# A change to a kernel

A Trainium2 kernel in raw Bass. Each change is traced through the code before it is run; then its result is given, and at the end why.

## The inputs

From the reference program:

~~~python
D_MODEL = 1024
BATCH = 1
SEQ = 1024
DEPTH = 1
CHUNK = 64
HEAD_DIM = 64
EPS = 1e-6
ROPE_THETA = 10000.0
A_HEADS = 4
A_LEFT_CHUNKS = 8
A_BAND = (A_LEFT_CHUNKS + 1) * CHUNK
REL_CLIP = 128
B_HEADS = 4
IDX_HEADS = 4
IDX_DIM = 64
TOPK_MAX = 256
Q_BLOCK = 128
C_WIDTH = 512
C_BLOCKS = 8
C_BLOCK_DIM = C_WIDTH // C_BLOCKS
C_CONV = 4
LRU_C = 8.0
N_BRANCH = 3
A_WIDTH = A_HEADS * HEAD_DIM
B_WIDTH = B_HEADS * HEAD_DIM
MIX_WIDTH = A_WIDTH + B_WIDTH + C_WIDTH
D_FF = -(-8 * D_MODEL // (3 * 256)) * 256
IN_SPLITS = (A_WIDTH, A_WIDTH, A_WIDTH,
             B_WIDTH, B_WIDTH, B_WIDTH,
             IDX_HEADS * IDX_DIM, IDX_DIM, IDX_HEADS,
             C_WIDTH, C_WIDTH,
             N_BRANCH * D_MODEL)
D_IN = sum(IN_SPLITS)
DEPTH_2 = 2
GRID_W = 64
CTX_LEN = 256
NEG = -1e30
ROPE_DIM = 64
A_HEADS_2 = 8
A_KV_HEADS = 2
A_HEAD_DIM = ROPE_DIM
A_WINDOW = 128
B_HEAD_DIM = ROPE_DIM
C_HEADS = 4
C_Q_RANK = 256
C_KV_RANK = 128
C_NOPE_DIM = 128
C_ROPE_DIM = ROPE_DIM
def setup_inputs(seed=0):
    out = dict(first_inputs(seed))
    for name, value in second_inputs(seed + 1).items():
        if name != "x":
            out[name + "_2"] = value
    return out
def setup_inputs(seed=0):
    import zlib
    import numpy as np
    out = dict(_drawn_inputs(seed))
    spreads = {}
    factors = {'g_mix': 4.74,
     'qk_gain_a': 8.0,
     'rel_bias': 8.0,
     'qk_gain_b': 8.0,
     'g_idx_k': 8.0,
     'conv_b': 2.806,
     'lru_ba': 8.0,
     'lru_bx': 8.0,
     'b_gate': 8.0,
     'g_ffn': 3.933,
     'ev_norm_g_2': 8.0,
     'ev_b_ada_2': 3.501,
     'ev_a_sink_2': 8.0,
     'ev_b_lambda_2': 8.0,
     'ev_b_subln_g_2': 8.0,
     'od_norm_g_2': 8.0,
     'od_b_ada_2': 5.267,
     'od_c_q_norm_g_2': 8.0,
     'od_c_kv_norm_g_2': 8.0,
     'od_d_rpb_2': 64.0,
     'final_norm_g_2': 9.018}
    for name, (base, spread) in spreads.items():
        noise = np.random.default_rng([zlib.crc32(name.encode()), seed]).standard_normal(out[name].shape)
        drawn = base * np.exp(spread * noise) if base else spread * noise
        out[name] = jnp.asarray(drawn.astype(out[name].dtype))
    for name, factor in factors.items():
        out[name] = (out[name] * factor).astype(out[name].dtype)
    return out
~~~

## The kernel

This version passes the check below. Parts that the changes do not touch are left out, as marked.

~~~python
import numpy as np
import concourse.bass as bass
from concourse import mybir
F = mybir.dt.float32
R = mybir.dt.float32r
ACT = mybir.ActivationFunctionType
ALU = mybir.AluOpType
AX = mybir.AxisListType
P = 128
T = 1024
TC = 1280
EPS = 1e-6
# ... lines 13 to 16 left out
CH1 = [(0, 512), (512, 512)]
CH2 = [(0, 512), (512, 512), (1024, 256)]
def weight_tiles():
    tiles = [("iq0", 8, 128), ("iq1", 8, 128), ("ikw", 8, 68)]
# ... lines 21 to 29 left out
            tiles += [(f"{pairs[n + 1][0]}{s}{pairs[n + 1][1]}", 8, 128) for s in "qk"]
# ... lines 31 to 33 left out
    f0 = 0
# ... lines 35 to 42 left out
    tiles += [("fk0", 8, 128), ("fv0", 8, 128)]
# ... lines 44 to 62 left out
    at, out = 0, {}
# ... lines 64 to 74 left out
    at, out = 0, {}
# ... lines 76 to 79 left out
class Signal:
    def __init__(self, nc, name, by=1):
        self.sem, self.by, self.count = nc.alloc_semaphore(name), by, 0
        self.known, self.table = {}, {}
# ... lines 84 to 86 left out
    def __init__(self, name, e, fences):
        self.name, self.e, self.n, self.fences = name, e, 0, fences
        self.seen, self.newest = {}, None
    def says(self, signal, key):
        signal.count += signal.by
        if signal.by == 1:
            self.n += 1
            who, n = self.name, self.n
            self.newest = (signal, key)
        else:
            who, n = signal, signal.count
        signal.table[key] = (signal.count, who, n, dict(self.seen))
        return signal.sem, signal.by
    def wait_ge(self, signal, key):
        if key not in signal.known:
            assert not self.e.real, key
            return
        count, who, n, past = signal.known[key]
        if self.seen.get(who, 0) >= n:
            return
        if self.e.real:
            self.e.engine.wait_ge(signal.sem, count)
        for x, m in past.items():
            if self.seen.get(x, 0) < m:
                self.seen[x] = m
        self.seen[who] = n
# ... lines 113 to 118 left out
class Chip:
    def __init__(self, engine=None):
        self.engine, self.real = engine or self, engine is not None
# ... lines 122 to 126 left out
class Memory:
    def __init__(self, nc):
        self.nc, self.at, self.n, self.marks = nc, (nc.sbuf_base + 63) // 64 * 64, 0, []
    def __call__(self, shape, dt=F):
# ... lines 131 to 142 left out
        self.at = self.marks.pop()
    def over(self, at):
        self.marks.append(self.at)
        self.at = at
        return _Over(self)
class _Over:
    def __init__(self, mem):
        self.mem = mem
# ... lines 151 to 153 left out
        self.mem.at = self.mem.marks.pop()
class Step:
    def __init__(self, kind, **what):
        self.kind = kind
# ... lines 158 to 164 stand in the diff
MOVES, GATE_STORES, RING = 12, 4, 6
class Signals:
# ... lines 167 to 173 stand in the diff
         self.lo_g, self.cos, self.pad, self.scaled, self.colmask, self.outg) = self.all
        self.move = [Signal(nc, f"move{n}", 16) for n in range(MOVES)]
        self.gate_store = [Signal(nc, f"gate_store{n}", 16) for n in range(GATE_STORES)]
        self.raw = [Signal(nc, f"raw{n}", 16) for n in range(2)]
        self.ring = [Signal(nc, f"ring{n}", 16) for n in range(RING)]
        self.out = Signal(nc, "out", 16)
        self.all += self.move + self.gate_store + self.raw + self.ring + [self.out]
# ... lines 181 to 183 left out
class Plan:
    def __init__(self, nc, S):
        self.nc, self.S, self.steps, self.n = nc, S, [], 0
        self.PS = nc.alloc_psum_tensor("PS", [P, 4096], F)
        self.bank_free = [[] for _ in range(8)]
        self.turns = self.fill_turns = self.moves = self.gate_stores = 0
        self.moved = [None] * MOVES
        self.gates_moved = [None] * GATE_STORES
        self.pending = []
    def id(self):
        self.n += 1
        return self.n
    def add(self, kind, **what):
        self.steps.append(Step(kind, **what))
    def bank(self, b):
        return self.PS[:, 512 * b:512 * b + 512]
    def take(self, banks=None):
# ... lines 201 to 207 left out
    def move(self, out, in_, after=(), on="pool"):
        n = self.id()
        if on == "act":
            slot = self.gate_stores % GATE_STORES
            self.gate_stores += 1
            signal, before = self.S.gate_store[slot], self.gates_moved[slot]
            self.gates_moved[slot] = (signal, n)
        else:
            slot = self.moves % MOVES
            self.moves += 1
            signal, before = self.S.move[slot], self.moved[slot]
            self.moved[slot] = (signal, n)
        self.add("move", on=on, out=out, in_=in_, after=list(after), before=before, signal=signal, n=n)
        self.pending.append((signal, n))
        return (signal, n)
# ... lines 223 to 225 left out
class Fill:
    def __init__(self, jobs, steps):
        self.jobs, self.left, self.done = jobs, steps, 0
    def pull(self, n):
        for _ in range(n):
            if next(self.jobs, self) is self:
                self.left = 0
                return
            self.left, self.done = max(0, self.left - 1), self.done + 1
    def drain(self):
        for _ in self.jobs:
            pass
        self.left = 0
class Keys:
    def __init__(self, hi, lo, p0, p1, a):
        self.hi, self.lo, self.p0, self.p1, self.a = hi, lo, p0, p1, a
    def __call__(self, n):
        return self.hi[self.p0:self.p1, self.a:self.a + n], self.lo[self.p0:self.p1, self.a:self.a + n]
    def after(self, n):
        return Keys(self.hi, self.lo, self.p0, self.p1, self.a + n)
def pair(hi, lo, p0, p1, a, n):
    return hi[p0:p1, a:a + n], lo[p0:p1, a:a + n]
# ... lines 248 to 254 stand in the diff
        self.E = [mem([P, width]) for _ in range(4 + second)]
        self.second = second
        self.sums = [mem([P, 8]) for _ in range(4 + second)]
        self.pth = [mem([P, 512], R) for _ in range(2)]
        self.ptl = [mem([P, 512], R) for _ in range(2)]
        ne = len(self.E)
        self.e_free = [[] for _ in range(ne)]
        self.e_unread = [False] * ne
# ... lines 263 to 284 stand in the diff
        while self.e_unread[e]:
            self.step()
        f["e"], f["free"] = e, list(self.e_free[e])
        E, sums = self.E[e], self.sums[e]
        f["E"], f["sums"] = E, sums
        f["pad_at"] = [E[:, c:c + 128] for c in f.get("pads", ())]
        base = self.s_at[f["s"]]
        f["softs"] = []
# ... lines 293 to 299 stand in the diff
    def soft3(self, f):
        E = f["E"]
        if "first" in f:
            f0 = f["first"]
            f["from_first"] = f0["ready"]
            f0["ready"] = [(self.S.norm, f["n"])]
            self.e_free[f["e"]] = [(self.S.norm, f["n"])]
        elif f.get("lam"):
            f["ready"] = [(self.S.scaled, f["n"])]
        else:
            spans = []
            for _, n, e0, _ in f["pieces"]:
                if spans and spans[-1][1] == e0:
                    spans[-1][1] = e0 + n
                else:
                    spans.append([e0, e0 + n])
            f["spans"] = [E[:, c0:c1] for c0, c1 in spans]
            f["ready"] = [(self.S.norm, f["n"])] + [(self.S.pad, f["n"])] * bool(f["pad_at"])
        self.p.add("soft3", f=f)
    def queue(self, u):
        fr = [f for f in u["fronts"] if "first" not in f]
# ... lines 321 to 345 left out
        def multiply(g, r):
            last = g == len(groups) - 1
            self.p.add("pv", u=un, g=g, free=self.p.bank_free[ob] if g == 0 else [], last=last, O=O,
                       terms=[(vh, vl, self.pth[r][:, 256 * i:256 * i + 256], self.ptl[r][:, 256 * i:256 * i + 256])
# ... lines 350 to 362 left out
    def step(self):
        self.todo.pop(0)()
    def run(self, units, ready, fill=None, head=0, tail=None, rest=None):
        self.start()
        one = len(self.s_at) == 1
# ... lines 368 to 370 left out
        late = None
        for nu, u in enumerate(units):
            fr = u["fronts"]
            left = 0
            for i, f in enumerate(fr):
                f["n"] = self.p.id()
                pieces = self.qk(f)
                free = self.s_free[f["s"]]
                if i == 0:
                    left = (1 if one else len(pieces)) * (len(fr) - 1)
                for a, (o, terms) in enumerate(pieces):
                    end = a == len(pieces) - 1
                    self.p.add("qk", n=f["n"], out=o, terms=terms, free=free if a == 0 else [], end=end)
                    if end:
# ... lines 385 to 387 left out
                        late = (u, f)
# ... lines 389 to 414 left out
        if fill:
            fill.drain()
        if tail:
            tail((self.S.qk, late[1]["n"]))
        while self.todo:
            if rest:
                rest.pull(-(-rest.left // (len(self.todo) + 1)))
            self.step()
        self.behind()
        if rest:
            rest.drain()
# ... lines 426 to 431 stand in the diff
        if f is u["fronts"][-1]:
            while self.todo:
                self.step()
            self.queue(u)
class Crossed:
    def __init__(self, p, mem, ring, o_banks, fill_banks, np=2):
        self.p, self.S, self.PS = p, p.S, p.PS
        self.ring, self.o_banks, self.fill_banks = ring, o_banks, fill_banks
        self.P = [mem([P, 2, 512]) for _ in range(np)]
        self.h = [mem([P, 2, 512], R) for _ in range(2)]
        self.l = [mem([P, 2, 512], R) for _ in range(2)]
        self.scratch = mem([P, 3, 512])
        self.U, self.L, self.G = (self.scratch[:, i, :] for i in range(3))
        self.p_free, self.h_free = [[] for _ in self.P], [[], []]
        self.u_free = []
        self.nr = self.nx = 0
        self.later = []
        self.last_pv = None
    def start(self):
        self.ring_free = [[t for b in pair_ for t in self.p.bank_free[b]] for pair_ in self.ring]
# ... lines 452 to 459 left out
    def peak(self, products, reduces, after, m_free):
        r, at, free = self.next_ring()
        n = self.p.id()
        parts, ops = [], []
        for two in zip(*products):
# ... lines 465 to 473 left out
    def tops(self, mm, m, after, m_free, mw=None, mc=None, sinks=(), sink=None, p_=None, ph=None, pl=None):
        r, at, free = self.next_ring()
        n = self.p.id()
        S = self.S
# ... lines 478 to 486 left out
        r, at, free = self.next_ring()
        n = self.p.id()
        passes = []
# ... lines 490 to 498 left out
        for c, w, L, X in masks:
            for h in range(2):
                passes.append((self.PS[:, at[h] + c:at[h] + c + w], L[h], X[h]))
        passes = [(o, L, X, i < 2, i >= len(passes) - 2) for i, (o, L, X) in enumerate(passes)]
# ... lines 503 to 507 left out
        before = self.h_free[j]
# ... lines 509 to 517 left out
    def gather(self, x, q0, values, first, last, after, extra=None):
        lead, rest = [], []
# ... lines 520 to 529 left out
        free = [t for b in self.o_banks for t in self.p.bank_free[b]] if first else []
        self.p.add("gather", x=x["n"], lead=lead, rest=rest, free=free, after=list(after))
        self.last_pv = (self.S.pv, ("x", x["n"]))
    def settle(self, w, gate=None, gate_there=(), y=None, y_free=(), then=None):
# ... lines 534 to 536 left out
        U, L, G = self.U[:, 0:w], self.L[:, 0:w], self.G[:, 0:w]
# ... lines 538 to 557 left out
    def run(self, chunks, keys, queries, ext, sm, values, after, v_after, fill=None, extra=None, settled=None, hook=None, end=None):
        total = sum(len(steps) for _, _, steps in chunks)
        first_pv = list(v_after)
        behind = []
# ... lines 562 to 569 left out
        for q0, w, steps in chunks:
# ... lines 571 to 594 left out
def schedule(nc, S, w, vec_d, cst_d, tab_d, xT, ctxT, biasA, biasD, lruw, out):
    W_AT, _ = weight_offsets()
# ... lines 597 to 599 left out
    mem = Memory(nc)
    PS, bank, bank_free, take, move = p.PS, p.bank, p.bank_free, p.take, p.move
# ... lines 602 to 615 left out
    tabs = mem([P, 2, T])
# ... lines 617 to 660 left out
        _, kt, m = order[i]
# ... lines 662 to 672 left out
    def linear_steps(name, rhs, chunks, evac, rows=P, banks=None):
        get, kt, release, split_w = w_get(name)
        for n, (t0, tn) in enumerate(chunks):
# ... lines 676 to 688 left out
        for _ in linear_steps(*args, **kw):
# ... lines 690 to 693 left out
    def split(hi, lo, src, after=()):
# ... lines 695 to 698 left out
        def __init__(self, rs, sq):
            self.rs, self.sq = rs, sq
            self.free, self.n, self.t = [[] for _ in sq], 0, {}
        def add(self, c, x, tn, after=()):
            r = self.rs[c][:, 0:tn]
            n = p.id()
            if c not in self.t:
                p.add("square", n=n, x=x, q=r, r=None, after=list(after))
                self.t[c] = [(S.square, n)]
                return
            i = self.n % len(self.sq)
            self.n += 1
            p.add("square", n=n, x=x, q=self.sq[i][:, 0:tn], r=r, after=list(after) + self.free[i], before=self.t[c])
            self.t[c] = self.free[i] = [(S.sumsq, n)]
    def norm_bufs(ns, nr, nt, pieces=None):
        pieces = pieces or [mem([P, 512]) for _ in range(ns + nr + nt)]
# ... lines 715 to 722 left out
        bank_free[b] = [(S.root, n)]
        return (S.recip, n)
    def norm_split(src, kt, ones, chunks, g, shift, ready, hi, lo, bufs, sums=None):
# ... lines 726 to 732 left out
        for c, (t0, tn) in enumerate(chunks):
# ... lines 734 to 738 left out
        for c, (t0, tn) in enumerate(chunks):
# ... lines 740 to 764 left out
    def post(items, bufs, between=None, after=()):
# ... lines 766 to 813 left out
        for _ in token_major_steps(z, tiles, parts_, z_events, None, out_t):
# ... lines 815 to 817 left out
        for k0 in range(0, tiles, 4):
# ... lines 819 to 829 left out
        free = [[] for _ in bufs]
# ... lines 831 to 865 left out
    def weave(main, side, every):
        for n, _ in enumerate(main):
            yield
            if n % every == every - 1:
                next(side, None)
        yield from side
    def y_store(j, yt, n, after=()):
# ... lines 873 to 876 left out
        X = mem([P, 8, T])
# ... lines 878 to 885 left out
    for c, (t0, tn) in enumerate(CH1):
# ... lines 887 to 1068 left out
                def steps():
                    if n_ab:
                        yield from value_steps(at.fill_banks)
                        yield from token_major_steps(zv, 8, [(vh, vl, 0, 0, 128)], ev["v"], at.fill_banks, [])
                    for k_, j_ in nxt:
                        sw = "swap32" if k_ == "b" else None
                        yield from qk_job("q", zq, k_, j_, at.fill_banks)
                        yield from weave(qk_job("k", zk, k_, j_, at.fill_banks),
                                         post_steps([(zq, CH1, g2[k_][:, :], sw, ev["q"] + [t_g[k_]])],
                                                    pieces, at.pt_banks, done), 2)
                        yield from post_steps([(zk, CH1, vc(f"{k_}k_g"), sw, ev["k"] + done)], pieces, at.pt_banks, done)
                def tail(scored):
                    if nxt == [("a", 1)]:
                        bias_t[:] = [move(bias[:, :, :], biasA[:, 2:4, :], [(S.max, (units[-1]["fronts"][-1]["n"], 0))])]
                    if nxt:
                        ready[:] = split(kh[:, :], kl[:, :], zk[:, :], done + [scored])
                        ready.extend(split(qh[:, :], ql[:, :], zq[:, :], done + [scored]))
# ... lines 1086 to 1111 left out
                                      "keys": [(128 * (y - lo), vh[:, y, :], vl[:, y, :]) for y in tiles],
# ... lines 1113 to 1153 left out
        X = mem([P, 8, TC])
# ... lines 1155 to 1160 left out
        def add_to(d, sums=None):
# ... lines 1162 to 1177 left out
        sums = Squares(bufs[1], bufs[0])
# ... lines 1179 to 1181 left out
        sums = Squares(bufs[1], bufs[0])
# ... lines 1183 to 1185 left out
        f0 = 0
# ... lines 1187 to 1217 left out
        mod, gs = mods["ev"]
# ... lines 1219 to 1221 left out
        for on in ("act", "dve", "pool"):
            p.add("ready", on=on, after=events)
    with mem:
        at = Crossed(p, mem, [(0, 1), (2, 3)], (4, 5), [6, 7])
        kh, kl = mem([P, TC], R), mem([P, TC], R)
# ... lines 1227 to 1229 left out
        zq, zg = mem([P, TC]), mem([P, TC])
# ... lines 1231 to 1238 left out
        zs = at.scratch[:, 0:2, :].rearrange("p a c -> p (a c)")
# ... lines 1240 to 1255 left out
        ek_t, steps = z_linear("ek", zk)
        for _ in steps:
            pass
        eq_t, steps = z_linear("eq0", zq, 0.125)
        for _ in steps:
            pass
        ev_t, steps = z_linear("ev", zg)
        for n, _ in enumerate(steps):
# ... lines 1264 to 1315 left out
        chunks = [(q0, w, [(seg, masked(seg)) for seg in steps]) for q0, w, steps in window_steps]
        z_free, q_done = list(tok_t), []
        ext_free = []
        for j in range(4):
# ... lines 1320 to 1330 left out
            for b in range(10):
                if b < 8:
                    first, end = max(0, b - 1), min(8, b + 2)
# ... lines 1334 to 1350 left out
            fill.drain()
# ... lines 1352 to 1377 left out
        fq_events = q_done
        p.fence()
    with mem:
        inner_at = mem.at
        mem([P, 11136])
        z_at = mem.at
        assert z_at == zq_at
# ... lines 1385 to 1401 stand in the diff
            yield from linear_steps(name, h_rhs, chunks, e_, banks=banks)
            gate_done[:] = e_.events
        def parts_of(nxt, after):
# ... lines 1405 to 1422 stand in the diff
            def load_steps():
                free = [list(ready), list(ready)]
                for k in range(7):
                    z = (zk, zv)[k % 2]
                    t = move(z[:, :], y_d[k], free[k % 2] + stored + [(S.lin, ("eg7", 2))])
# ... lines 1428 to 1431 left out
            def finish_steps(h, free, banks):
                p.add("gsilu", n=h, z=zg[:, :], after=gate_done)
                for c, (t0, tn) in enumerate(CH2):
                    yc, r = yt[:, t0:t0 + tn], zq[:, t0:t0 + tn]
                    n = p.id()
                    p.add("square", n=n, x=yc, q=r, r=None, after=list(free))
                    yield
                    b = take(banks)
                    m = mean(bank(b)[:, 0:tn], cc("o128"), r, [(S.square, n)], b)
                    t = root(r, bank(b)[:, 0:tn], b, m)
# ... lines 1442 to 1447 stand in the diff
            for h in range(4):
                nxt = {s: f"f{s}{h + 1}" for s in "qkv"} if h < 3 else {}
                done = []
                def steps():
                    if h:
# ... lines 1453 to 1460 stand in the diff
                def tail(scored):
                    if h < 3:
                        ready[:] = parts_of("qk", done + [scored])
                units = []
                for b0 in range(0, 10, 2):
                    n, k0 = (TC, 0) if b0 < 8 else (256, T)
                    fronts = []
# ... lines 1468 to 1475 stand in the diff
                    units.append({"fronts": fronts,
# ... lines 1477 to 1485 stand in the diff
            p.fence()
    with mem:
        X = mem([P, 8, TC])
# ... lines 1489 to 1492 left out
        def add_gated(d, sums=None):
# ... lines 1494 to 1501 left out
        sums = Squares(bufs[1], bufs[0])
# ... lines 1503 to 1505 left out
        mod, gs = mods["od"]
        h_ready = modulated("od", bufs, sums)
        x_done = [t_store] + [t for x in h_ready.values() for t in x]
    with mem:
# ... lines 1510 to 1512 left out
        at = Attention(p, mem, [[0, 1], [2, 3]], [4, 5], [6], [7], T)
        zq, zk, zv, zg, yt = mem([P, T]), mem([P, TC]), mem([P, TC]), mem([P, T]), mem([P, T])
        qh, ql = mem([P, T], R), mem([P, T], R)
        kh, kl = mem([P, TC], R), mem([P, TC], R)
        CHO = {"q": CH1, "k": CH2, "v": CH2}
        for _ in next_steps(CHO, {s: f"d{s}0" for s in "qkv"}, None):
# ... lines 1519 to 1535 left out
        ready = parts_of("qk", ev["q"] + ev["k"])
# ... lines 1537 to 1540 left out
            def steps():
                yield from token_major_steps(zv, 10, [(vh, vl, 0, 0, 128)], ev["v"], at.fill_banks, [])
                yield from next_steps(CHO, nxt, at.fill_banks)
# ... lines 1544 to 1546 left out
            def tail(scored):
                if j < 3:
                    ready[:] = parts_of("qk", ev["q"] + ev["k"] + [scored])
                    bias_inner(j + 1, bias_t + [(S.max, (scored[1], 1))])
# ... lines 1551 to 1567 left out
                            "pieces": [(s0, n, 128 * (first - tiles[0]), bias), (s0 + n, 256, 768, None)],
# ... lines 1569 to 1682 left out
        late = [(mem([P, T], R), mem([P, T], R)) for _ in range(4)]
        X = mem([P, 8, T])
# ... lines 1685 to 1697 left out
        sums = Squares(rs, sq)
# ... lines 1699 to 1704 left out
        for c, (t0, tn) in enumerate(CH1):
# ... lines 1706 to 1713 left out
    pe.e.engine.matmul(o, L[0], X[0], start=start, stop=False)
    pe.e.engine.matmul(o, L[0], X[1], start=False, stop=False)
    return pe.e.engine.matmul(o, L[1], X[0], start=False, stop=stop)
def tensor_program(pe, p):
    S, e, PS, ident = p.S, pe.e.engine, p.PS, p.ident
    for s in p.steps:
# ... lines 1720 to 1745 left out
        elif s.kind == "rotate":
# ... lines 1747 to 1750 left out
            e.matmul(s["o"], s["swap"], s["z"], start=True, stop=True).then_inc(*pe.says(S.swap, s["n"]))
        elif s.kind == "tok":
# ... lines 1753 to 1758 left out
            m.then_inc(*pe.says(S.tok, s["n"]))
        elif s.kind == "wi":
# ... lines 1761 to 1766 left out
            m.then_inc(*pe.says(S.idx, "wi"))
        elif s.kind == "index":
# ... lines 1769 to 1772 left out
            m.then_inc(*pe.says(S.idx, s["n"]))
        elif s.kind == "mod":
# ... lines 1775 to 1778 left out
            m.then_inc(*pe.says(S.mod, (s["of"], s["m"])))
        elif s.kind == "lrugate":
# ... lines 1781 to 1784 left out
            e.matmul(s["o"], s["L"], s["X"], start=True, stop=True).then_inc(*pe.says(S.lrum, s["n"]))
        elif s.kind == "qk":
            for ev in s["free"]:
                pe.wait_ge(*ev)
            for x, (q, k) in enumerate(s["terms"]):
# ... lines 1790 to 1795 stand in the diff
            for ev in s["free"]:
                pe.wait_ge(*ev)
            for i, x in enumerate(s["blocks"]):
                m = e.transpose(PS[:, s["out"] + 128 * i:s["out"] + 128 * i + 128], x, ident)
            m.then_inc(*pe.says(S.turn, (s["u"], s["g"])))
        elif s.kind == "pv":
# ... lines 1802 to 1811 left out
            m.then_inc(*pe.says(S.pv, (s["u"], g)))
        elif s.kind == "peak":
# ... lines 1814 to 1817 left out
            last = len(s["parts"]) - 2
            for i, (o, q, k) in enumerate(s["parts"]):
                m = e.matmul(o, q, k, start=True, stop=True)
                if i >= last:
                    m.then_inc(*pe.says(S.peak, (s["n"], i - last)))
        elif s.kind == "tops":
# ... lines 1824 to 1826 left out
            e.transpose(s["o"], s["mm"], ident).then_inc(*pe.says(S.peak, (s["n"], "turned")))
        elif s.kind == "cross":
# ... lines 1829 to 1832 left out
            last = len(s["passes"]) - 2
            for i, (o, L, X, start, stop) in enumerate(s["passes"]):
                m = e.matmul(o, L, X, start=start, stop=stop)
                if i >= last:
                    m.then_inc(*pe.says(S.cross, (s["n"], i - last)))
# ... lines 1838 to 1850 left out
    S, e = p.S, act.e.engine
# ... lines 1852 to 2021 left out
def vector_program(dve, p):
    S, e = p.S, dve.e.engine
    for s in p.steps:
# ... lines 2025 to 2195 left out
            e.tensor_tensor(s["mod"], s["o"], s["b"], ALU.add).then_inc(*dve.says(S.lru, ("mods", kind)))
# ... lines 2197 to 2218 left out
        elif s.kind == "merge":
            key = s["key"]
# ... lines 2221 to 2226 left out
            else:
                if s["i"] == 2:
                    dve.wait_ge(S.merge, ((key[0], key[1], 1), "sum"))
                e.tensor_tensor(s["t"], s["o"], s["gate"], ALU.mult).then_inc(*dve.says(S.merge, (key, "x")))
                dve.wait_ge(S.merge, (key, "x"))
                e.tensor_tensor(s["mg"], s["mg"], s["t"], ALU.add).then_inc(*dve.says(S.merge, (key, "sum")))
# ... lines 2233 to 2246 left out
        elif s.kind == "soft1":
            f = s["f"]
            sums, scale, n, softs = f["sums"], f.get("scale", 1.0), f["n"], f["softs"]
            bound = sums[:, 0:1]
            alone = len(softs) == 1 and softs[0][2] is None and scale == 1.0
            first = "most" if "sink" in f else "bound"
            dve.wait_ge(S.qk, n)
            for ev in f["free"]:
                dve.wait_ge(*ev)
            for a, (src, d, bias) in enumerate(softs):
                if bias is None:
                    e.tensor_reduce(bound if alone else sums[:, 1 + a:2 + a], src, AX.X, ALU.max,
                                    negate=alone).then_inc(*dve.says(S.max, (n, first if alone else a)))
# ... lines 2260 to 2262 left out
            if not alone:
                dve.wait_ge(S.max, (n, len(softs) - 1))
                if len(softs) == 2:
                    e.tensor_scalar(bound, sums[:, 1:2], sums[:, 2:3], -scale, ALU.max, ALU.mult).then_inc(*dve.says(S.max, (n, first)))
                else:
                    e.tensor_scalar(bound, sums[:, 1:2], -scale, None, ALU.mult).then_inc(*dve.says(S.max, (n, first)))
            if "sink" in f:
# ... lines 2270 to 2275 stand in the diff
            rs, total = sums[:, 6:7], sums[:, 3:4]
            dve.wait_ge(S.exp, n)
# ... lines 2278 to 2282 left out
            elif two:
                total = sums[:, 7:8]
                e.tensor_tensor(total, sums[:, 3:4], sums[:, 4:5], ALU.add).then_inc(*dve.says(S.norm, (n, "total")))
# ... lines 2286 to 2292 stand in the diff
                dve.wait_ge(S.norm, (n, "lam"))
                for ev in f["from_first"]:
                    dve.wait_ge(*ev)
                e.scalar_tensor_tensor(out=a, in0=b, scalar=rs, in1=a, op0=ALU.mult, op1=ALU.add).then_inc(*dve.says(S.norm, n))
            elif not f.get("lam"):
# ... lines 2298 to 2305 left out
        elif s.kind == "attended" and s["gate"] is not None:
            dve.wait_ge(S.pv, (s["u"], s["g"]))
# ... lines 2308 to 2325 left out
        elif s.kind == "peak":
            dve.wait_ge(S.peak, (n, 0))
            dve.wait_ge(S.peak, (n, 1))
# ... lines 2329 to 2356 left out
                e.scalar_tensor_tensor(out=s["L"], in0=s["t"], scalar=1.0, in1=s["L"], op0=ALU.add,
                                       op1=ALU.mult).then_inc(*dve.says(S.norm, (n, "gate")))
# ... lines 2359 to 2388 left out
def gpsimd_program(pool, p):
    S, e = p.S, pool.e.engine
    for s in p.steps:
# ... lines 2392 to 2414 left out
        elif s.kind == "rotate":
            pool.wait_ge(S.swap, n)
            for ev in s["free_x"]:
                pool.wait_ge(*ev)
            e.tensor_tensor(s["x"], s["z"], s["cos"], ALU.mult).then_inc(*pool.says(S.cos, n))
# ... lines 2420 to 2429 left out
                    m = e.memset(x, 0.0)
                m.then_inc(*pool.says(S.pad, f["n"]))
# ... lines 2432 to 2438 stand in the diff
        elif s.kind == "colmask":
            pool.wait_ge(*s["after"])
# ... lines 2441 to 2616 left out
def kernel(**inputs):
# ... lines 2618 to 2622 left out
    for name, a in arrays.items():
        feed[f"in_{name}"] = np.ascontiguousarray(a)
        args.append(nc.dram_tensor(f"in_{name}", a.shape, F, kind="ExternalInput").ap())
# ... lines 2626 to 2630 left out
~~~

## The check

Each version is built for the chip and then run in the instruction-level simulator with its race detector on. The run must end, and the outputs must be finite and agree with the reference within bounds. A version can fail by a data race, a semaphore race, a deadlock, NaN or inf, wrong values, a read of memory that it has not written, or a refusal by the build. The simulator fills memory that was never written with NaN and refuses most reads of bytes that still belong to an earlier tile.

## Change 1, to the kernel above

~~~diff
--- before.py
+++ after.py
@@ -158,7 +158,7 @@
         self.what = {name: list(x) if isinstance(x, list) else x for name, x in what.items()}
     def __getitem__(self, name):
         return self.what.get(name)
-SIGNALS = ["eps", "lin", "mean", "swap", "tok", "qk", "turn", "pv", "idx", "lrum", "mod", "peak", "cross",
+SIGNALS = ["eps", "lin", "mean", "swap", "tok", "qk", "turn", "pv", "idx", "lrum", "mod", "peak", "cross", "side",
            "evac", "hi", "square", "root", "shift", "exp", "gateact", "lruact",
            "lo", "sumsq", "recip", "scale", "rot", "addx", "merge", "max", "norm", "score", "topk", "lru", "bias", "outd",
            "lo_g", "cos", "pad", "scaled", "colmask", "outg"]
@@ -167,7 +167,7 @@
     def __init__(self, nc):
         made = {name: Signal(nc, name) for name in SIGNALS}
         self.all = list(made.values())
-        (self.eps, self.lin, self.mean, self.swap, self.tok, self.qk, self.turn, self.pv, self.idx, self.lrum, self.mod, self.peak, self.cross,
+        (self.eps, self.lin, self.mean, self.swap, self.tok, self.qk, self.turn, self.pv, self.idx, self.lrum, self.mod, self.peak, self.cross, self.side,
          self.evac, self.hi, self.square, self.root, self.shift, self.exp, self.gateact, self.lruact,
          self.lo, self.sumsq, self.recip, self.scale, self.rot, self.addx, self.merge, self.max, self.norm, self.score,
          self.topk, self.lru, self.bias, self.outd,
@@ -248,7 +248,7 @@
 def s_start(n):
     return 128 if n % 512 == 128 and n > 512 else 0
 class Attention:
-    def __init__(self, p, mem, s_banks, pt_banks, o_banks, fill_banks, width, second=0):
+    def __init__(self, p, mem, s_banks, pt_banks, o_banks, fill_banks, width, second=0, last=None):
         self.p, self.S = p, p.S
         self.s_at = [512 * b[0] for b in s_banks]
         self.s_banks, self.pt_banks, self.o_banks, self.fill_banks = s_banks, pt_banks, o_banks, fill_banks
@@ -263,22 +263,25 @@
         self.pt_free = [[] for _ in range(2)]
         self.ns = self.nb = self.nr = self.np = 0
         self.n_e = [0, 0]
+        self.last = last
+        self.most = [mem([P, 2]) for _ in range(2)] if last else None
     def start(self):
         self.s_free = [[t for b in banks for t in self.p.bank_free[b]] for banks in self.s_banks]
         self.todo, self.behind = [], None
     def qk(self, f):
         s = f["s"] = self.ns % len(self.s_at)
         self.ns += 1
-        out = []
+        out, f["banks"] = [], []
         for c0, cn, terms in f["chunks"]:
             at = self.s_at[s] + c0
             while cn:
                 m = min(cn, 512 - at % 512)
+                f["banks"].append(at // 512)
                 out.append((self.p.PS[:, at:at + m], [(L, kf(m)) for L, kf in terms]))
                 terms = [(L, kf.after(m)) for L, kf in terms]
                 at, cn = at + m, cn - m
         return out
-    def soft1(self, f):
+    def soft1(self, f, together=False):
         k = 1 if f.get("second") else 0
         e = 4 + self.n_e[1] % self.second if k else self.n_e[0] % 4
         self.n_e[k] += 1
@@ -293,7 +296,8 @@
         for c0, n, e0, bias in f["pieces"]:
             src, d = self.p.PS[:, base + c0:base + c0 + n], E[:, e0:e0 + n]
             f["softs"].append((src, d, bias))
-        self.p.add("soft1", f=f)
+        if not together:
+            self.p.add("soft1", f=f)
     def soft2(self, f):
         self.p.add("soft2", f=f)
         self.s_free[f["s"]] = [(self.S.exp, f["n"])]
@@ -426,6 +430,76 @@
         for s, banks in enumerate(self.s_banks):
             for b in banks:
                 self.p.bank_free[b] = self.s_free[s]
+    def both(self, fronts):
+        passes, banks = [], {}
+        for h, f in enumerate(fronts):
+            f["n"] = self.p.id()
+            t = 0
+            scores = self.qk(f)
+            for bank, (o, terms) in zip(f["banks"], scores):
+                piece = [(L[a], X[b]) for L, X in terms for a, b in ((0, 0), (0, 1), (1, 0))]
+                for i, (L, X) in enumerate(piece):
+                    first, last = i == 0, i == len(piece) - 1
+                    passes.append([t, h, o, L, X, first, last, None, h == 1 and first and bank in banks])
+                    t += o.shape[1]
+                if h == 0:
+                    banks[bank] = passes[-1]
+            passes[-1][7] = (self.S.qk, f["n"])
+        shared = [x for b, x in banks.items() if b in fronts[1]["banks"]]
+        for x in shared:
+            x[7] = (self.S.side, fronts[0]["n"])
+        passes.sort(key=lambda x: x[0:2])
+        self.p.add("both", passes=[x[2:] for x in passes], n=fronts[0]["n"], free=[t for f in fronts for t in self.s_free[f["s"]]])
+    def run_both(self, units, ready, fill=None, head=0, tail=None, rest=None):
+        self.start()
+        self.p.add("ready", on="pe", after=list(ready))
+        left = 2 * len(units)
+        late = None
+        for nu, u in enumerate(units):
+            fr = u["fronts"]
+            for a in (0, 2):
+                f0, f1 = fr[a:a + 2]
+                self.both((f0, f1))
+                if late:
+                    self.finish(late)
+                joint = self.most is not None and len(f0["pieces"]) == 2
+                self.soft1(f0, joint)
+                self.soft1(f1, joint)
+                if joint:
+                    self.p.add("soft1s", f=f0, f2=f1, most=self.most[self.ns // 2 % 2][:, :],
+                               last=self.p.PS[:, self.last:self.last + 512].rearrange("p (a c) -> p a c", a=2))
+                late = (u, f1)
+                turns = -(-len(self.todo) // (2 - a // 2))
+                n = -(-fill.left // left) if fill else 0
+                left -= 1
+                at_step = [n * i // 4 for i in range(5)]
+                for i in range(4):
+                    if i == 1:
+                        self.soft2(f0)
+                    if i == 2:
+                        self.soft2(f1)
+                    if i == 3:
+                        self.soft3(f0)
+                    for _ in range(turns * i // 3 - turns * (i - 1) // 3 if i else 0):
+                        self.step()
+                    if fill:
+                        fill.pull(at_step[i + 1] - at_step[i])
+            if fill and nu == 0:
+                fill.pull(max(0, head - fill.done))
+        self.finish(late)
+        if fill:
+            fill.drain()
+        if tail:
+            tail((self.S.qk, late[1]["n"]))
+        while self.todo:
+            if rest:
+                rest.pull(-(-rest.left // (len(self.todo) + 1)))
+            self.step()
+        self.behind()
+        if rest:
+            rest.drain()
+        for b in {b for banks in self.s_banks for b in banks}:
+            self.p.bank_free[b] = [t for s, banks in enumerate(self.s_banks) if b in banks for t in self.s_free[s]]
     def finish(self, late):
         u, f = late
         self.soft3(f)
@@ -1385,17 +1459,32 @@
         mem([P, TC])
         zk, zv, zg, yt = (mem([P, TC]) for _ in range(4))
         qh, ql, kh, kl = (mem([P, TC], R) for _ in range(4))
-        pieces = [zg[:, 0:512], zg[:, 512:1024]]
         ev = {}
+        zs = zg[:, 0:T]
+        zs_free = []
         def next_steps(chunks, nxt, banks):
             for s, z, scale in (("q", zq, 0.125), ("k", zk, 1.0), ("v", zv, 1.0)):
                 if s in nxt:
                     e_ = copy_to(lambda t0, tn: z[:, t0:t0 + tn], scale)
                     yield from linear_steps(nxt[s], h_rhs, chunks[s], e_, banks=banks)
                     ev[s] = e_.events
-        def rotate_steps(nxt, banks, done):
-            yield from post_steps([(z, CH2, None, "swap32", ev[s]) for s, z in (("k", zk), ("q", zq)) if s in nxt],
-                                  pieces, banks, done)
+        def rotate_steps(nxt, done):
+            for s, z in (("k", zk), ("q", zq)):
+                if s not in nxt:
+                    continue
+                there = [move(zs[32 * a:32 * a + 32, :], z[32 * (a ^ 1):32 * (a ^ 1) + 32, 0:T], list(ev[s]) + zs_free)
+                         for a in range(4)]
+                for _ in range(6):
+                    yield
+                done += ev[s]
+                zs_free.clear()
+                for t0, tn in CH1:
+                    n = p.id()
+                    cos, sin = (tabs[:, a, t0:t0 + tn] for a in range(2))
+                    p.add("turned", n=n, z=z[:, t0:t0 + tn], x=zs[:, t0:t0 + tn], cos=cos, sin=sin, after=list(ev[s]) + there)
+                    done.append((S.rot, ("sum", n)))
+                    zs_free.append((S.rot, ("sum", n)))
+                    yield
         gate_done = []
         def gate_steps(name, chunks, free, banks):
             e_ = copy_to(lambda t0, tn: zg[:, t0:t0 + tn], after=free)
@@ -1405,18 +1494,19 @@
             events = split(kh[:, :], kl[:, :], zk[:, :], after) if "k" in nxt else []
             return events + split(qh[:, :], ql[:, :], zq[:, :], after)
         CHE = {s: CH2 for s in "qkv"}
-        for _ in next_steps(CHE, {"k": "fk0", "v": "fv0"}, None):
-            pass
         ev["q"] = fq_events
         done = []
-        for _ in rotate_steps("k", None, done):
+        for _ in next_steps(CHE, {"k": "fk0"}, None):
             pass
+        for _ in weave(next_steps(CHE, {"v": "fv0"}, None), rotate_steps("k", done), 2):
+            pass
+        done += fq_events
         ready = parts_of("qk", done)
         y_free = []
         with mem.over(inner_at):
             vh, vl = mem([P, 10, 128], R), mem([P, 10, 128], R)
             g8 = mem([P, 1])
-            at = Attention(p, mem, [[0, 1, 2]], [3, 4], [5], [6, 7], TC, 1)
+            at = Attention(p, mem, [[0, 1, 4], [2, 3, 4]], [5], [6], [7], TC, 1, 512 * 4)
             assert mem.at <= z_at
             p.add("gain8", out=g8[:, :], g=vc("subln"))
             stored, y_parts = [], []
@@ -1442,6 +1532,7 @@
                     p.add("subln", n=(h, c), y=yc, g8=g8[:, 0:1], r=r, z=zg[:, t0:t0 + tn], after=[t, (S.gateact, h)])
                     yield
                 normed = (S.outd, ("sub", h, 2))
+                zs_free.append(normed)
                 y_free[:] = [y_store(4 + h, yt, TC, [normed]) if h < 3 else normed]
                 stored.extend(y_free)
                 p.add("ready", on="act", after=[normed])
@@ -1453,8 +1544,9 @@
                         yield from finish_steps(h - 1, ready, at.fill_banks)
                     yield from token_major_steps(zv, 10, [(vh, vl, 0, 0, 128)], ev["v"], at.fill_banks, [])
                     if h < 3:
-                        yield from next_steps(CHE, nxt, at.fill_banks)
-                        yield from rotate_steps(nxt, at.fill_banks, done)
+                        qk, v = ({s: x for s, x in nxt.items() if s in of} for of in ("qk", "v"))
+                        yield from next_steps(CHE, qk, at.fill_banks)
+                        yield from weave(next_steps(CHE, v, at.fill_banks), rotate_steps(nxt, done), 2)
                     else:
                         yield from gate_steps("eg7", CH2, done, at.fill_banks)
                         yield from load_steps()
@@ -1468,8 +1560,15 @@
                     for b in (b0, b0 + 1):
                         for i in range(2):
                             q = pair(qh, ql, 64 * i, 64 * i + 64, 128 * b, 128)
-                            f = {"pieces": [(0, n, 0, None)], "lam": True,
-                                 "chunks": [(0, n, [(q, Keys(kh, kl, 64 * i, 64 * i + 64, k0))])]}
+                            keys = [Keys(kh, kl, 64 * i, 64 * i + 64, a) for a in (0, T)]
+                            c0 = 1280 if i else 2048
+                            if n == TC:
+                                f = {"pieces": [(0, T, 0, None), (c0, 256, T, None)], "lam": True,
+                                     "chunks": [(0, T, [(q, keys[0])]), (c0, 256, [(q, keys[1])])]}
+                                if i == 0:
+                                    f["chunks"].reverse()
+                            else:
+                                f = {"pieces": [(0, n, 0, None)], "lam": True, "chunks": [(0, n, [(q, keys[1])])]}
                             if i:
                                 f["first"], f["second"] = fronts[-1], True
                             fronts.append(f)
@@ -1477,9 +1576,9 @@
                                   "keys": [(128 * y, vh[:, k0 // 128 + y, :], vl[:, k0 // 128 + y, :])
                                            for y in range(n // 128)],
                                   "evac": (yt[:, 128 * b0:128 * b0 + 256], slice(0, P), None, y_free)})
-                at.run(units, ready, Fill(steps(), 10 + (76 if h < 3 else 52)), 10, tail,
+                at.run_both(units, ready, Fill(steps(), 10 + (76 if h < 3 else 52)), 10, tail,
                        Fill(gate_steps(f"eg{4 + h}", CH2, done, at.fill_banks), 24) if h < 3 else None)
-                ready = list(ready) + bank_free[5]
+                ready = list(ready) + bank_free[6]
             for _ in finish_steps(3, ready, None):
                 pass
             y_parts += split(Hh[:, 7, :], Hl[:, 7, :], yt[:, :], y_free)
@@ -1790,6 +1889,15 @@
                 m = matmul3(pe, s["out"], q, k, x == 0, x == len(s["terms"]) - 1)
             if s["end"]:
                 m.then_inc(*pe.says(S.qk, s["n"]))
+        elif s.kind == "both":
+            for ev in s["free"]:
+                pe.wait_ge(*ev)
+            for o, L, X, first, last, done, behind in s["passes"]:
+                if behind:
+                    pe.wait_ge(S.side, s["n"])
+                m = e.matmul(o, L, X, start=first, stop=last)
+                if done is not None:
+                    m.then_inc(*pe.says(*done))
         elif s.kind == "turn":
             for ev in s["ready"]:
                 pe.wait_ge(*ev)
@@ -2270,6 +2378,16 @@
                 dve.wait_ge(S.max, (n, "most"))
                 e.tensor_scalar(bound, bound, p.nsink[:, f["sink"]:f["sink"] + 1], None,
                                 ALU.min).then_inc(*dve.says(S.max, (n, "bound")))
+        elif s.kind == "soft1s":
+            f, f2, most = s["f"], s["f2"], s["most"]
+            for x in (f, f2):
+                dve.wait_ge(S.qk, x["n"])
+                e.tensor_reduce(x["sums"][:, 1:2], x["softs"][0][0], AX.X, ALU.max).then_inc(*dve.says(S.max, (x["n"], 0)))
+            e.tensor_reduce(most, s["last"], AX.X, ALU.max).then_inc(*dve.says(S.max, (f["n"], 1)))
+            dve.wait_ge(S.max, (f["n"], 1))
+            for i, x in enumerate((f, f2)):
+                e.tensor_scalar(x["sums"][:, 0:1], x["sums"][:, 1:2], most[:, i:i + 1], -1.0, ALU.max,
+                                ALU.mult).then_inc(*dve.says(S.max, (x["n"], "bound")))
         elif s.kind == "soft3":
             f = s["f"]
             sums, E, n, two = f["sums"], f["E"], f["n"], len(f["softs"]) == 2
@@ -2286,7 +2404,7 @@
                 dve.wait_ge(S.norm, (n, "total"))
             e.reciprocal(rs, total).then_inc(*dve.says(S.norm, (n, "recip")))
             if "first" in f:
-                k = f["softs"][0][1].shape[1]
+                k = sum(x[1].shape[1] for x in f["softs"])
                 a, b = f["first"]["E"][:, 0:k], E[:, 0:k]
                 dve.wait_ge(S.norm, (n, "recip"))
                 e.tensor_scalar(rs, rs, p.lam_t[:, 1:2], None, ALU.mult).then_inc(*dve.says(S.norm, (n, "lam")))
@@ -2432,7 +2550,7 @@
         elif s.kind == "soft3":
             f = s["f"]
             if f.get("lam") and "first" not in f:
-                k = f["softs"][0][1].shape[1]
+                k = sum(x[1].shape[1] for x in f["softs"])
                 pool.wait_ge(S.norm, (f["n"], "recip"))
                 e.tensor_scalar(f["E"][:, 0:k], f["E"][:, 0:k], f["sums"][:, 6:7], None,
                                 ALU.mult).then_inc(*pool.says(S.scaled, f["n"]))
~~~

### Trace

1. Hunks in order.
 - `SIGNALS` and the unpacking gain `side`, in the same place in both.
 - `Attention` gains `last` and two `most` tiles [P,2].
 - `qk` records banks. `soft1` may skip its step.
 - New `both` and `run_both`.
 - `pieces` goes. `zs = zg[:, 0:T]` and `zs_free` come. `rotate_steps` now uses four DMA moves and a `turned` step.
 - The startup order of fk0/fv0 is woven.
 - Banks become scores [0,1,4],[2,3,4], turn [5], output [6], fill [7].
 - `finish_steps` adds `normed` to `zs_free`, and the q,k / v steps are woven.
 - Fronts get two pieces, and `bank_free[6]` replaces `[5]`.
 - The tensor program gains `both`, and the vector program gains `soft1s`.
 - `k` becomes a sum over the softs, in vector and gpsimd.

2. Space. `mem([P, 11136])` gives 44544 bytes below `z_at`. The inner tiles are vh and vl 2×5120 = 10240, E 5×5120 = 25600, and pth/ptl 4×2048 = 8192, total 44032. With 64-byte rounding (the allocator body is left out), g8 adds 64, sums 5×64 = 320 and most 2×64 = 128. The sum is 44544. `assert mem.at <= z_at` holds, exactly.

3. Score addresses. `s_at` is [0, 1024].
 - Front i=0: (0,1024) fills banks 0 and 1; c0=2048 gives columns 2048:2304, bank 4 low half.
 - Front i=1: base 1024, banks 2 and 3; c0=1280 gives 2304:2560, bank 4 high half. `m = min(256, 512 - 256)` is 256.
 - The `last` view 2048:2560 as [P,2,256] has f0 in row 0 and f1 in row 1.
 - Each pair consumes two `ns`, so f0 always gets slot 0, in every head.

4. Do two row tiles collide in bank 4? f0 uses partitions 0:64, f1 uses 64:128. The PSUM page of the Trainium skill says different row tiles writing one bank at once collide. f0's chunks are reversed, so its bank 4 passes have t = 0, 256, 512. f1 has bank 2 at 0, 512, 1024, bank 3 at 1536, 2048, 2560, and bank 4 at 3072, 3328, 3584. The third f0 pass carries `(S.side, n)`, and f1's pass at 3072 has `behind` true, so `pe.wait_ge(S.side, s["n"])` precedes it. The increment sits on the matmul itself. Closed.

5. Does a start flag spoil another group? f1's `start=True` in bank 4 clears the bits of the bank, not the data. f0's group there has already ended, so nothing more accumulates. The other interleaved groups are in banks 0/1 against 2/3. For the 256-wide unit, f0 is in bank 0 and f1 in bank 2, `shared` is empty and `behind` is false. Closed.

6. Completion keys. `passes[-1][7]` is set after each front, so f0's qk falls on its bank 1 pass at t=3328 and f1's on t=3584. Neither is the side pass. After the sort f1's is the last pass, so `tail`'s `scored` covers both fronts' reads of q and k.

7. Slot reuse. `free` joins `s_free` of both slots, the exp events of both previous fronts, before any pass. `soft2` runs for both at i=1 and i=2, before the next `both`. Bank 4 is thus read out in full before it is rewritten. At the end `bank_free[4]` takes the events of both slots.

8. `soft1s` omits the loop over `f["free"]`, which used to order E's reuse. Can ACT overwrite E too early? E[4] is used by every f1. Its last reader is the vector `scalar_tensor_tensor` in `soft3`, added by `finish(late)` before `soft1s`, so the new bound increment follows it on the vector queue. E[0..3] serve two f0 per unit and return after two units; their last readers are the turns. With `turns` = ceil(len/2) at a=0 and the full length at a=2, the three i-steps telescope to `turns`, so `todo` is empty before `both` of the unit after next. PE matmuls complete in program order, and `dve.wait_ge(S.qk, x["n"])` therefore follows those transposes. ACT follows the bound. Closed, although the wait is gone.

9. Do sums and `most` hold? `sums[:, 0:1]` was last read by exp, which vector awaited in `soft3`. The column-1 maxima and `most` are read after `dve.wait_ge(S.max, (f["n"], 1))`, whose count lies above both (n,0) increments. The pointer scalar, `most[:, i:i + 1]`, is fp32. `most` is written and read by the vector engine only, alternating, with waits in between. The reduction reads bank 4 only after both qk events, and exp starts only after the bounds, so vector and ACT do not meet in bank 4.

10. Totals. With two softs `total` is column 3 plus column 4, into column 7, through the existing `elif two` branch. Both scaling lines now span 1024+256 = 1280 columns, matching e0=0 and e0=T. The combined E is what the turns read. For 256 columns the sum is 256. The body of the ACT `soft2` is left out; the later attention uses the same two-piece form.

11. Rotation. Moves write zs rows 32a from rows 32(a^1) of z, columns 0:1024, after `ev[s] + zs_free`. `turned` waits on all four moves, so z is not altered under a DMA read. Columns 1024:1280 get no rotation; `tabs` is only T wide, so none was available for them before, and `done += ev[s]` orders them. The q moves wait on k's two rot sums. The handler of `turned` is not printed; the diff does not add one, and the earlier section's `zs` over scratch suggests an existing user. Whether it exists cannot be settled from the lines shown.

12. zg shared with the gate. Gate eg4 writes zg in `rest` with `free = done`, which by then contains all rot sums. Head 1 runs `finish_steps(0)`, whose subln reads zg and which appends `normed`; only then do new moves overwrite zs. Is `done` empty in head 3 a hazard? The last zs moves belong to head 2 and gate eg6 already waited for them; `p.add("ready", on="act", after=[normed])` orders the rest, as copies on ACT. zq as scratch r is finished by the same `normed`.

13. Weight order. Startup takes fk0 then fv0, and each head takes q, k, then v, the same sequence as before. In `weave` the v linear is main and the moves are side; `ev["k"]` is set because the qk generator has finished. v's evacuation follows PE matmuls issued after the token transposes that read zv.

14. Single turn bank and fill bank. The turn step's bank choice is in left-out lines; its `ready` waits and evacuations are added in plan order. The later attention also passes a single fill bank. Output bank 6 matches `bank_free[6]`. All new waits name events of earlier steps, except `side`, which precedes its wait within the sorted passes (512 < 3072), and `(f["n"], 1)` in `soft1s`, which the reduction just before the wait increments. No cycle appears.

15. Weighing. No printed line gives a fault. The riskiest new access is f1's bank 4 write beside f0's, closed by `pe.wait_ge(S.side, s["n"])`; next is E's reuse without `f["free"]`, closed by the qk wait behind the emptied `todo`. What remains is the unseen `turned` handler and the single turn bank. The forecast is that the version passes.

Verdict before the run: it passes the check (chance of passing: 84 in 100).

### Result

The version passed the check.

## Why change 1 passed

A near version failed with a data race:

~~~text
PsumBankConflict: PSUM bank conflict (core 0): PE WRITE(PS) and the earlier PE WRITE(PS) both use PSUM bank 2, partitions 0-31, and nothing orders them: the earlier instruction is PE instruction #9948 and engine PE is only synchronized with PE instructions through #9933. PSUM collision: two Tensor Engine matmuls from different row tiles (stationary operands at SBUF partitions 0 and 64, tiling mode 64x128) write the same PSUM bank quadrant (partitions 0-127 and 0-127) without ordering. The PE array runs different row tiles of one tiling mode concurrently; on trn2 this is NRT error 1004 (PSUM_COLLISION) at 4 or more fp32 columns per matmul and silently wrong sums at 1-2 columns.
[cut]
~~~

From that version to this one (the hunks that bear on the fault; 7 others are left out):

~~~diff
--- before.py
+++ after.py
@@ -159,5 +159,5 @@
     def __getitem__(self, name):
         return self.what.get(name)
-SIGNALS = ["eps", "lin", "mean", "swap", "tok", "qk", "turn", "pv", "idx", "lrum", "mod", "peak", "cross",
+SIGNALS = ["eps", "lin", "mean", "swap", "tok", "qk", "turn", "pv", "idx", "lrum", "mod", "peak", "cross", "side",
            "evac", "hi", "square", "root", "shift", "exp", "gateact", "lruact",
            "lo", "sumsq", "recip", "scale", "rot", "addx", "merge", "max", "norm", "score", "topk", "lru", "bias", "outd",
@@ -168,5 +168,5 @@
         made = {name: Signal(nc, name) for name in SIGNALS}
         self.all = list(made.values())
-        (self.eps, self.lin, self.mean, self.swap, self.tok, self.qk, self.turn, self.pv, self.idx, self.lrum, self.mod, self.peak, self.cross,
+        (self.eps, self.lin, self.mean, self.swap, self.tok, self.qk, self.turn, self.pv, self.idx, self.lrum, self.mod, self.peak, self.cross, self.side,
          self.evac, self.hi, self.square, self.root, self.shift, self.exp, self.gateact, self.lruact,
          self.lo, self.sumsq, self.recip, self.scale, self.rot, self.addx, self.merge, self.max, self.norm, self.score,
@@ -249,7 +249,7 @@
     return 128 if n % 512 == 128 and n > 512 else 0
 class Attention:
-    def __init__(self, p, mem, s_banks, pt_banks, o_banks, fill_banks, width, second=0, s_at=None):
+    def __init__(self, p, mem, s_banks, pt_banks, o_banks, fill_banks, width, second=0, last=None):
         self.p, self.S = p, p.S
-        self.s_at = s_at or [512 * b[0] for b in s_banks]
+        self.s_at = [512 * b[0] for b in s_banks]
         self.s_banks, self.pt_banks, self.o_banks, self.fill_banks = s_banks, pt_banks, o_banks, fill_banks
         self.E = [mem([P, width]) for _ in range(4 + second)]
@@ -429,33 +432,23 @@
                 self.p.bank_free[b] = self.s_free[s]
     def both(self, fronts):
-        sides = []
-        for f in fronts:
+        passes, banks = [], {}
+        for h, f in enumerate(fronts):
             f["n"] = self.p.id()
-            pieces = []
-            for o, terms in self.qk(f):
-                pieces.append([(o, L[a], X[b]) for L, X in terms for a, b in ((0, 0), (0, 1), (1, 0))])
-            sides.append(list(zip(f["banks"], pieces)))
-        free = [t for f in fronts for t in self.s_free[f["s"]]]
-        passes = []
-        def put(h, piece, i):
-            o, L, X = piece[i]
-            passes.append([o, L, X, i == 0, i == len(piece) - 1, h])
-        alone = []
-        for bank, piece in sides[0]:
-            w = piece[0][0].shape[1]
-            mate = next((x for c, x in sides[1] if c != bank and x[0][0].shape[1] == w and len(x) == len(piece)), None)
-            if mate is None:
-                alone.append((0, piece))
-                continue
-            sides[1] = [x for x in sides[1] if x[1] is not mate]
-            for i in range(len(piece)):
-                put(0, piece, i)
-                put(1, mate, i)
-        for h, piece in alone + [(1, x) for _, x in sides[1]]:
-            for i in range(len(piece)):
-                put(h, piece, i)
-        last = {x[5]: i for i, x in enumerate(passes)}
-        self.p.add("both", passes=[(o, L, X, a, b, fronts[h]["n"] if last[h] == i else None)
-                                   for i, (o, L, X, a, b, h) in enumerate(passes)], free=free)
+            t = 0
+            scores = self.qk(f)
+            for bank, (o, terms) in zip(f["banks"], scores):
+                piece = [(L[a], X[b]) for L, X in terms for a, b in ((0, 0), (0, 1), (1, 0))]
+                for i, (L, X) in enumerate(piece):
+                    first, last = i == 0, i == len(piece) - 1
+                    passes.append([t, h, o, L, X, first, last, None, h == 1 and first and bank in banks])
+                    t += o.shape[1]
+                if h == 0:
+                    banks[bank] = passes[-1]
+            passes[-1][7] = (self.S.qk, f["n"])
+        shared = [x for b, x in banks.items() if b in fronts[1]["banks"]]
+        for x in shared:
+            x[7] = (self.S.side, fronts[0]["n"])
+        passes.sort(key=lambda x: x[0:2])
+        self.p.add("both", passes=[x[2:] for x in passes], n=fronts[0]["n"], free=[t for f in fronts for t in self.s_free[f["s"]]])
     def run_both(self, units, ready, fill=None, head=0, tail=None, rest=None):
         self.start()
@@ -1510,5 +1507,5 @@
             vh, vl = mem([P, 10, 128], R), mem([P, 10, 128], R)
             g8 = mem([P, 1])
-            at = Attention(p, mem, [[0, 1, 2], [2, 3, 4]], [5], [6], [7], TC, 1, [0, TC])
+            at = Attention(p, mem, [[0, 1, 4], [2, 3, 4]], [5], [6], [7], TC, 1, 512 * 4)
             assert mem.at <= z_at
             p.add("gain8", out=g8[:, :], g=vc("subln"))
@@ -1564,6 +1561,13 @@
                         for i in range(2):
                             q = pair(qh, ql, 64 * i, 64 * i + 64, 128 * b, 128)
-                            f = {"pieces": [(0, n, 0, None)], "lam": True,
-                                 "chunks": [(0, n, [(q, Keys(kh, kl, 64 * i, 64 * i + 64, k0))])]}
+                            keys = [Keys(kh, kl, 64 * i, 64 * i + 64, a) for a in (0, T)]
+                            c0 = 1280 if i else 2048
+                            if n == TC:
+                                f = {"pieces": [(0, T, 0, None), (c0, 256, T, None)], "lam": True,
+                                     "chunks": [(0, T, [(q, keys[0])]), (c0, 256, [(q, keys[1])])]}
+                                if i == 0:
+                                    f["chunks"].reverse()
+                            else:
+                                f = {"pieces": [(0, n, 0, None)], "lam": True, "chunks": [(0, n, [(q, keys[1])])]}
                             if i:
                                 f["first"], f["second"] = fronts[-1], True
@@ -1889,8 +1893,10 @@
             for ev in s["free"]:
                 pe.wait_ge(*ev)
-            for o, L, X, first, last, done in s["passes"]:
+            for o, L, X, first, last, done, behind in s["passes"]:
+                if behind:
+                    pe.wait_ge(S.side, s["n"])
                 m = e.matmul(o, L, X, start=first, stop=last)
                 if done is not None:
-                    m.then_inc(*pe.says(S.qk, done))
+                    m.then_inc(*pe.says(*done))
         elif s.kind == "turn":
             for ev in s["ready"]:
~~~

The weak place is the bank that two row tiles share. Front 0 contracts partitions 0 to 63 and front 1 partitions 64 to 127. Their 1280 score columns each need two and a half banks, so they meet in one.

In the near version `[0, TC]` put front 0 in columns 0:1280 and front 1 in 1280:2560, meeting in bank 2. Its pairing refused a mate in the same bank (`c != bank`), so both 256-column pieces of bank 2 were issued last, front 0's and then front 1's, with only queue order between them. The message names this: bank 2, stationary operands at partitions 0 and 64, PE synchronized only through #9933.

Now the shared bank is 4. Front 0's chunks are reversed, so its three bank 4 passes have t = 0, 256, 512, and the third increments `S.side` on the matmul. Front 1's first bank 4 pass, at t = 3072, is preceded by `pe.wait_ge(S.side, s["n"])`.

The rule comes from the message and from the PSUM page of the Trainium skill: different row tiles may not access one bank at the same time, and software must synchronize them. The remaining concurrent pairs lie in different banks: front 0's banks 4, 0 and 1 against front 1's banks 2 and 3, and at the end front 0's bank 1 against front 1's bank 4. The 256-wide units use banks 0 and 2 and share none.

The trace in hindsight. The forecast was right. Step 4 decided it, with steps 3 and 6 supplying addresses and the passes that signal. Recounted: 44032 + 64 + 320 + 128 = 44544 bytes, equal to 11136 × 4; front 0's qk increment at t = 3328, front 1's at 3584.

Step 2 assumed the 64-byte rounding, step 11 the `turned` handler, step 10 the ACT body and step 14 the turn-bank choice; all sit on left-out lines. The pass settles, for the simulator, that the space fits, that `turned` is handled, and that dropping the `f["free"]` waits in `soft1s` leaves no race. A chip was not run.

To carry over. When matmuls of two row tiles of one tiling mode are interleaved, list the PSUM bank quadrants that each side writes; for every bank quadrant in both lists, find a semaphore wait or an explicit drain between the one side's last matmul there and the other side's first, since TensorE queue order does not separate different row tiles of one tiling mode.
